# A change to a kernel

A Trainium2 kernel in raw Bass. Each change is traced through the code before it is run; then its result is given, and at the end why.

## The inputs

From the reference program:

~~~python
D_MODEL = 2048
BATCH = 1
SEQ = 256
DEPTH = 2
CHUNK = 64
N_MIXERS = 2
N_ATTN_LAYERS = (DEPTH + 1) // 2
N_CONV_LAYERS = DEPTH // 2
HEAD_DIM = 64
N_Q_HEADS = D_MODEL // HEAD_DIM
N_KV_HEADS = 8
GROUPS = N_Q_HEADS // N_KV_HEADS
WINDOW = 128
WINDOW_CHUNKS = WINDOW // CHUNK
ROPE_THETA = 500000.0
ROT_DIM = HEAD_DIM // 4
ROT_HALF = ROT_DIM // 2
CONV_WIDTH = 31
D_FF = 5632
FFN_CONV_WIDTH = 3
LN_EPS = 1e-5
ALPHA = (2.0 * DEPTH) ** 0.25
BETA = (8.0 * DEPTH) ** -0.25
kernel_name = "hybrid_swa_sink_conformer_convffn_deepnorm"
_drawn_inputs = setup_inputs
def setup_inputs(seed: int = 0) -> dict:
    key = jax.random.key(seed)
    ks = jax.random.split(key, 20)
    f32 = jnp.float32
    d, hd = D_MODEL, N_Q_HEADS * HEAD_DIM
    kvd = N_KV_HEADS * HEAD_DIM
    def nrm(k, shape, scale):
        return jax.random.normal(k, shape, f32) * scale
    return {
        "x": jax.random.normal(ks[0], (BATCH, SEQ, d), f32),
        "attn_wq": nrm(ks[1], (N_ATTN_LAYERS, d, hd), d ** -0.5),
        "attn_wk": nrm(ks[2], (N_ATTN_LAYERS, d, kvd), d ** -0.5),
        "attn_wv": nrm(ks[3], (N_ATTN_LAYERS, d, kvd), d ** -0.5 * BETA),
        "attn_wo": nrm(ks[4], (N_ATTN_LAYERS, hd, d), hd ** -0.5 * BETA),
        "attn_sinks": nrm(ks[5], (N_ATTN_LAYERS, N_Q_HEADS), 0.5),
        "conv_w_in": nrm(ks[6], (N_CONV_LAYERS, d, 2 * d), d ** -0.5),
        "conv_dw": nrm(ks[7], (N_CONV_LAYERS, CONV_WIDTH, d), CONV_WIDTH ** -0.5),
        "conv_norm_g": 1.0 + nrm(ks[8], (N_CONV_LAYERS, d), 0.02),
        "conv_norm_b": nrm(ks[9], (N_CONV_LAYERS, d), 0.02),
        "conv_w_out": nrm(ks[10], (N_CONV_LAYERS, d, d), d ** -0.5 * BETA),
        "ffn_w_up": nrm(ks[11], (DEPTH, d, 2 * D_FF), d ** -0.5),
        "ffn_dw": nrm(ks[12], (DEPTH, FFN_CONV_WIDTH, 2 * D_FF), FFN_CONV_WIDTH ** -0.5),
        "ffn_w_down": nrm(ks[13], (DEPTH, D_FF, d), D_FF ** -0.5 * BETA),
        "norm_g": 1.0 + nrm(ks[14], (DEPTH, 2, d), 0.02),
        "norm_b": nrm(ks[15], (DEPTH, 2, d), 0.02),
    }
def setup_inputs(seed=0):
    import zlib
    import numpy as np
    out = dict(_drawn_inputs(seed))
    spreads = {}
    factors = {'attn_sinks': 199.414,
     'conv_norm_g': 69.848,
     'conv_norm_b': 67.961,
     'attn_wq': 3.494,
     'attn_wk': 3.481,
     'attn_wv': 2.712,
     'attn_wo': 2.69}
    for name, (base, spread) in spreads.items():
        noise = np.random.default_rng([zlib.crc32(name.encode()), seed]).standard_normal(out[name].shape)
        drawn = base * np.exp(spread * noise) if base else spread * noise
        out[name] = __import__('jax').numpy.asarray(drawn.astype(out[name].dtype))
    for name, factor in factors.items():
        out[name] = (out[name] * factor).astype(out[name].dtype)
    return out
~~~

## The kernel

This version passes the check below. Parts that the changes do not touch are left out, as marked.

~~~python
from contextlib import ExitStack
import numpy as np
import concourse.bass as bass
from concourse import mybir
ACT = mybir.ActivationFunctionType
ALU = mybir.AluOpType
AX = mybir.AxisListType
F32 = mybir.dt.float32
F32R = mybir.dt.float32r
P = 128
T = 256
TT = T // P
D = 2048
KD = D // P
F = 5632
KF = F // P
# ... lines 17 to 21 left out
CHUNK = 64
# ... lines 23 to 30 left out
BANK = 512
SBUF_START = 16512
RING = 4
CE = 1024
HALF = D // 2
AB = 4
BEGUN_TAPS = 2
ACT_TAPS = [4] * (D // P - 2) + [6, 6]
PE_TAPS = [0] * (D // P - 2) + [5, 12]
# ... lines 40 to 50 stand in the diff
                         ("down0", F * D), ("w_in", D * 2 * D), ("w_out", D * D), ("up1", D * 2 * F),
                         ("down1", F * D)):
    TURN[_name] = _t
    _t += _elements // (P * CE * RING)
TURNS = _t
def broadcast_rows(vector, n=P):
    return bass.AP(tensor=vector.tensor, offset=vector.offset, ap=[[0, n]] + [list(d) for d in vector.ap[1:]])
def trunk(nc, x_in, wq, wk, wv, wo, sinks, w_in, conv_dw, conv_g, conv_b, w_out, w_up, ffn_dw, w_down,
          norm_g, norm_b, rope, out):
    with ExitStack() as ctx:
# ... lines 61 to 76 left out
        HT_AT = place[0]
        hT = put("hT", [P, KF, 2 * T], F32R)
        RING_AT = place[0]
        raw = put("raw", [P, RING, CE], F32)
        w_hi = put("w_hi", [P, RING, CE], F32R)
        w_lo = put("w_lo", [P, RING, CE], F32R)
# ... lines 83 to 95 left out
        TURNED_AT = place[0]
# ... lines 97 to 127 left out
        products = at("products", [P, max(ACT_TAPS), T], F32, HT_AT + 16384)
# ... lines 129 to 133 left out
        sums_hi = at("sums_hi", [P, 3, BANK], F32R, TURNED_AT + 6144)
        sums_lo = at("sums_lo", [P, 3, BANK], F32R, TURNED_AT + 12288)
# ... lines 136 to 141 left out
        hi_ready, lo_ready, chunks_done = sem("hi_ready"), sem("lo_ready"), sem("chunks_done")
# ... lines 143 to 150 left out
        rows_landed = [sem(f"rows_landed{i}") for i in range(4)]
# ... lines 152 to 159 left out
        def load(sp, turn, slot, sources):
            if not (isinstance(turn, int) and turn == 0):
                sp.wait_ge(lo_ready, turn * RING + (slot + 1 - RING))
            for i, source in enumerate(sources):
# ... lines 164 to 166 left out
                sp.dma_start(to, source).then_inc(raw_landed[slot], 16)
        def round_hi(a, turn, slot):
            a.wait_ge(raw_landed[slot], turn * 32 + 32)
            if not (isinstance(turn, int) and turn == 0):
                a.wait_ge(chunks_done, turn * RING + (slot + 1 - RING))
            nc.scalar.activation(w_hi[:, slot, :], raw[:, slot, :], ACT.Copy).then_inc(hi_ready, 1)
        def take_lo(v, turn, slot):
            v.wait_ge(hi_ready, turn * RING + (slot + 1))
            v.tensor_tensor(w_lo[:, slot, :], raw[:, slot, :], w_hi[:, slot, :].bitcast(F32),
                                    ALU.subtract).then_inc(lo_ready, 1)
        SPLIT = {}
        def splits(eng, turn, slots=range(RING)):
            for s in slots:
                (round_hi if eng is SPLIT["act"] else take_lo)(eng, turn, s)
        def split_turns(eng, first, n):
            if n == 1:
                splits(eng, first)
# ... lines 184 to 190 stand in the diff
                    bank_free(n)
                if n == len(parts) // 2 and middle is not None:
                    middle()
                for j, (k, col) in enumerate(products):
                    hi = src[:, k, tok * P:(tok + 1) * P]
                    lo = src[:, k, T + tok * P:T + (tok + 1) * P]
                    wh = w_hi[:, slot, col:col + BANK]
                    wl = w_lo[:, slot, col:col + BANK]
# ... lines 199 to 205 stand in the diff
        def product(bank, k, slot, src, first, last):
            tok, n = bank // 2, bank % 2
            hi = src[:, k, tok * P:(tok + 1) * P]
            lo = src[:, k, T + tok * P:T + (tok + 1) * P]
            wh = w_hi[:, slot, n * BANK:(n + 1) * BANK]
            wl = w_lo[:, slot, n * BANK:(n + 1) * BANK]
            nc.tensor.matmul(ps[:, bank, :], hi, wh, start=first, stop=False)
            nc.tensor.matmul(ps[:, bank, :], hi, wl, start=False, stop=False)
            return nc.tensor.matmul(ps[:, bank, :], lo, wh, start=False, stop=last)
        def four_parts(k):
            return [(tok * 2 + n, tok, [(k, n * BANK)]) for tok in range(TT) for n in range(2)]
        def source_wait(pe, src_ready, k):
            if src_ready is not None and src_ready[1][k] > 0:
                pe.wait_ge(src_ready[0], src_ready[1][k])
        def half_end(pe, name, src, kt, h, done, src_ready, order):
            for bank, k in order:
                if bank == 0:
                    source_wait(pe, src_ready, k)
                    pe.wait_ge(lo_ready, h * kt + (TURN[name] * RING + k + 1))
                mm = product(bank, k, k % RING, src, False, k == kt - 1)
                if bank == 3:
                    mm.then_inc(chunks_done, 1)
                elif k == kt - 1:
                    mm.then_inc(done, 1)
        def one_half(pe, name, src, kt, h, free, done, src_ready=None, first=0):
            for k in range(first, kt - RING):
                source_wait(pe, src_ready, k)
                rows_chunk(pe, h * (kt // RING) + (TURN[name] + k // RING), k % RING, src, four_parts(k), k == 0,
                           False, lambda b: pe.wait_ge(free, h * (b + 1) + 1))
            end = range(kt - RING, kt)
            order = [(bank, k) for bank in (0, 1) for k in end[:-1]] + [(bank, end[-1]) for bank in (0, 1)]
            order += [(bank, end[0]) for bank in (2, 3)] + [(bank, k) for bank in (2, 3) for k in end[1:]]
            half_end(pe, name, src, kt, h, done, src_ready, order)
        def form_product(form, buffer, wh, wl, bank, first, last):
            hi, lo = forms_hi[:, buffer, form], forms_lo[:, buffer, form]
# ... lines 241 to 247 stand in the diff
            pe.wait_ge(forms_split, n + 1)
            if first:
# ... lines 250 to 284 stand in the diff
                for w, of, ready in ((w_hi, 0, hi), (w_lo, 0, None), (w_hi, T, lo)):
                    if w is w_lo:
                        pe.wait_ge(lo_ready, TURN[name] * RING + 1)
                    for kk in range(2):
                        if ready is not None:
                            pe.wait_ge(ready, kk + 1)
                        for m in range(4):
                            col = (m // 2) * 512 + kk * 256 + (m % 2) * P
                            mm = nc.tensor.matmul(ps[:, m, of:of + T], w[:, 0, col:col + P], xT[:, kk, of:of + T],
                                                  start=(ready is hi and kk == 0), stop=False, skip_group_check=True)
                mm.then_inc(chunks_done, 1)
            def group(pair, b, before=None):
                for j in range(KD // 2):
                    slot = j % RING
                    turn = pair * 4 + (TURN[name] + 2 * b + j // RING)
# ... lines 300 to 306 left out
                    pe.wait_ge(lo_ready, turn * RING + (slot + 1))
                    for m in range(4):
                        for kk in range(2):
                            k = 2 * j + kk
                            bank = 4 * b + m
# ... lines 312 to 322 left out
                    mm.then_inc(chunks_done, 1)
# ... lines 324 to 334 left out
        def in_loads(sp):
            v = w_in[0].rearrange("(k p) (s c) -> p k s c", p=P, s=2)
            with sp.Fori(0, KD) as u:
                for q in range(RING):
                    load(sp, u + TURN["w_in"], q, [v[:, 4 * q:4 * q + 4, side, bass.ds(u * P, P)]
                                                   for side in range(2)])
        def half_loads(sp, name, kt):
            with sp.Fori(0, 2) as h:
                for k in range(kt):
                    v = w_view[name]
                    load(sp, h * (kt // RING) + (TURN[name] + k // RING), k % RING,
                         [v[:, k, bass.ds(h * HALF + n * BANK, BANK)] for n in range(2)])
        def down_loads(sp, l):
            n, first = KF // RING, TURN[f"down{l}"]
            def turn_loads(h, turn, r):
                for s in range(RING):
                    rowsv = w_down[l][bass.ds(r * (RING * P) + s * P, P), h * HALF:(h + 1) * HALF]
# ... lines 352 to 361 stand in the diff
            for i, v in enumerate((norm_g, norm_b)):
                eng.dma_start(rows[:, i, columns], broadcast_rows(v[n // 2, n % 2:n % 2 + 1, columns])
# ... lines 364 to 372 stand in the diff
                self.bank_done = sem(f"bank_done{n}")
                self.summed = sem(f"summed{n}")
                self.stats = sem(f"stats{n}")
# ... lines 376 to 382 left out
        norms = [Norm(n) for n in range(4)]
        res = sem("residual")
        shift_made, centred_a = sem("shift_made"), sem("centred_a")
        class Group:
            def __init__(self, n):
                self.free = sem(f"acc_free{n}")
# ... lines 389 to 399 left out
        sums_rounded, sums_split, pair_done = sem("sums_rounded"), sem("sums_split"), sem("pair_done")
        first_kept, corrected = sem("first_kept"), sem("corrected")
# ... lines 402 to 408 left out
        def ffn_act(a, l, g, b, t0, as_forms):
            s = ffn[l]
            turn = g * 2 + t0
            a.wait_ge(chunks_done, (turn + 2) * RING)
            for side in range(2):
                a.wait_ge(s.free, g * 2 + (side + 1 + 2))
                nc.scalar.activation(cross[:, side], ps[:, 4 * b + 2 * side:4 * b + 2 * side + 2, T:2 * T],
                                     ACT.Copy).then_inc(s.cross, 1)
            splits(a, turn + 2, [3])
            splits(a, turn + 3, [0])
            a.wait_ge(s.taps, (g + 1) * NT + 1)
            a.wait_ge(s.gated, g + 1)
            nc.scalar.activation(act[:], conv[:, 0], ACT.Silu).then_inc(s.act, 1)
            splits(a, turn + 3, [1])
            if not as_forms:
                a.wait_ge(s.gated, g + 2)
                nc.scalar.activation(hT[:, bass.ds(g * 2, 2), 0:T], up[:, 0], ACT.Copy).then_inc(s.hi, 1)
            splits(a, turn + 3, [2, 3])
            splits(a, turn + 4, [0, 1, 2])
        def add_cross(v, s, g, b):
            for side in range(2):
                v.wait_ge(s.cross, g * 2 + (side + 1))
# ... lines 431 to 437 stand in the diff
            v.wait_ge(s.lo, g + 1)
            v.wait_ge(s.taps, g * NT + 1)
            add_cross(v, s, g, b)
            splits(v, turn + 2, [3])
            tiles = [(side, m) for side in range(2) for m in range(2)]
            for j in range(FW):
                for n, (side, m) in enumerate(tiles):
                    tap = ffn_taps[:, l, FW - 1 - j, bass.ds(g * 2 + (side * KF + m), 1)]
                    if j == 0:
                        v.wait_ge(s.free, g * 2 + (side + 1 + 4))
                        if n == 0:
                            v.wait_ge(s.act, g + 1)
                            v.wait_ge(s.gated, g + 1)
                        nc.vector.tensor_scalar(conv[:, side, m], up[:, side, m], tap, None, ALU.mult
                                                ).then_inc(s.taps, 1)
                    else:
                        v.wait_ge(s.taps, g * NT + (4 * j - 2 + n))
                        nc.vector.scalar_tensor_tensor(
                            out=conv[:, side, m, j:T], in0=up[:, side, m, 0:T - j], scalar=tap,
                            in1=conv[:, side, m, j:T], op0=ALU.mult, op1=ALU.add).then_inc(s.taps, 1)
            splits(v, turn + 3, [0])
            v.wait_ge(s.act, g + 2)
            v.wait_ge(s.taps, (g + 1) * NT + 1)
            if as_forms:
                make_forms(v, l, g, turn)
            else:
                nc.vector.tensor_tensor(up[:, 0], act[:], conv[:, 1], ALU.mult).then_inc(s.gated, 1)
                splits(v, turn + 3, [1])
                v.wait_ge(s.gated, g + 2)
                v.wait_ge(s.hi, g + 2)
                h = hT[:, bass.ds(g * 2, 2), :]
# ... lines 469 to 475 stand in the diff
                return forms[:, bass.ds(g * 8 + i, n), :]
            nc.vector.tensor_tensor(form(0, 2), act[:, :, 0:P], conv[:, 1, :, 0:P], ALU.mult).then_inc(s.hi, 1)
            nc.vector.tensor_tensor(form(6, 2), act[:, :, P:T], conv[:, 1, :, P:T], ALU.mult).then_inc(s.gated, 1)
# ... lines 479 to 483 left out
            v.wait_ge(formed[l], g + (-2 * FORMS_FROM))
            nc.vector.tensor_tensor(form(4), form(1), form(2), ALU.subtract).then_inc(formed[l], 1)
            v.wait_ge(formed[l], g + (1 - 2 * FORMS_FROM))
# ... lines 487 to 513 left out
        def tile_glu(v, u):
            v.wait_ge(sigmoids, u + 1)
            v.wait_ge(chunks_done, (TURN["w_in"] + u + 1) * RING)
# ... lines 517 to 520 left out
        def tile_taps(v, u, between=None, ahead=None):
            o, n, count, last = conv_out[:, u], DVE_TAPS[u], sum(DVE_TAPS[:u]) + u, [0, 0]
# ... lines 523 to 525 left out
            for j in range(n):
                i = j % 2
                if j == add_at:
# ... lines 529 to 531 left out
                    v.wait_ge(taps, last[1 - i])
                    nc.vector.tensor_tensor(halves[1 - i], added[:], halves[1 - i], ALU.add).then_inc(taps, 1)
                    count += 1
                    last[1 - i] = count
                    if between is not None:
                        between()
                if last[i]:
                    v.wait_ge(taps, last[i])
# ... lines 540 to 543 left out
                last[i] = count
            v.wait_ge(taps, count)
            nc.vector.tensor_tensor(o, o, halves[n % 2], ALU.add).then_inc(part_sum, 1)
        def tile_sum(v, u):
            o = conv_out[:, u]
            v.wait_ge(part_sum, u + 1)
# ... lines 550 to 557 stand in the diff
            s = norms[n]
            tok, c = b // 2, h * 2 + b % 2
            cols = x[:, tok, c * BANK:(c + 1) * BANK]
            bank_complete(v, s, name, kt, h, b)
            if n % 2 == 1 and h == 1:
                v.wait_ge(corrected, (n + 1) * CORRECTIONS + 1)
# ... lines 564 to 567 left out
        def stat(v, s, h, b):
            tok, c = b // 2, h * 2 + b % 2
            v.wait_ge(s.summed, 4 * h + b + 2)
            nc.vector.bn_stats(stats[:, tok, c, :], x[:, tok, c * BANK:(c + 1) * BANK]).then_inc(s.stats, 1)
# ... lines 572 to 598 left out
        def centre(v, n, tok, c, columns=slice(0, BANK)):
            cols = x[:, tok, c * BANK + columns.start:c * BANK + columns.stop]
            nc.vector.tensor_scalar(cols, cols, mv[:, tok, 0:1], rstd[:, 0, tok:tok + 1],
                                    ALU.subtract, ALU.mult).then_inc(norms[n].centred, 1)
        def shift_first(a, n):
            a.wait_ge(norms[n].small, TOK_STEPS)
# ... lines 605 to 634 left out
        def turn_job(pe, bank, j, toks=range(TT)):
# ... lines 636 to 641 left out
        def affine(eng, n, j, pair=range(2)):
            s = norms[n]
            eng.wait_ge(s.turned, j + 1)
            if j >= 2:
                eng.wait_ge(s.hi, j)
                eng.wait_ge(s.lo, j)
            for kk in pair:
                k = 2 * j + kk
                src = ps[:, 4 + j % 4, kk * T:(kk + 1) * T]
                gain, bias = norm_cols[:, n, k:k + 1], norm_cols[:, 4 + n, k:k + 1]
                to = turned[:, j % 2, kk]
                if j % 2:
                    nc.vector.tensor_scalar(to, src, gain, bias, ALU.mult, ALU.add).then_inc(s.affine_v, 1)
                else:
                    nc.scalar.activation(to, src, ACT.Identity, bias=bias, scale=gain).then_inc(s.affine_a, 1)
        def low(v, n, j, pair=slice(0, 2)):
            s = norms[n]
            if j == 0:
                v.wait_ge(s.affine_a, pair.stop)
            v.wait_ge(s.hi, j + pair.stop if j == 0 else j + 2)
            ks = slice(2 * j + pair.start, 2 * j + pair.stop)
            hi = xT[:, ks, 0:T].bitcast(F32)
            nc.vector.tensor_tensor(xT[:, ks, T:2 * T], turned[:, j % 2, pair], hi, ALU.subtract).then_inc(s.lo, 1)
        def high(a, n, j, pair=slice(0, 2)):
            s = norms[n]
            a.wait_ge((s.affine_a, s.affine_v)[j % 2], 2 * (j // 2) + pair.stop)
            nc.scalar.activation(xT[:, 2 * j + pair.start:2 * j + pair.stop, 0:T], turned[:, j % 2, pair], ACT.Copy
                                 ).then_inc(s.hi, 1)
        def turn_act(a, n, between):
            a.wait_ge(norms[n].turned, 1)
            for k in range(2):
                nc.scalar.activation(xT[:, k, 0:T], ps[:, 4, k * T:(k + 1) * T], ACT.Identity,
                                     bias=norm_cols[:, 4 + n, k:k + 1], scale=norm_cols[:, n, k:k + 1]
                                     ).then_inc(norms[n].hi, 1)
            affine(a, n, 0)
            for j in range(1, KD // 2):
                if j % 2 == 0:
                    affine(a, n, j)
                high(a, n, j)
                between(j)
# ... lines 682 to 689 stand in the diff
                                               in1=rows[:, 0, c * BANK:(c + 1) * BANK], op0=ALU.mult, op1=ALU.mult
                                               ).then_inc(res, 1)
            for tok in range(TT):
                cols = x[:, tok, c * BANK:(c + 1) * BANK]
                v.wait_ge(res, n * 16 + 4 * c + tok + 1)
                nc.vector.tensor_tensor(cols, cols, rows[:, 1, c * BANK:(c + 1) * BANK], ALU.add
                                        ).then_inc(res, 1)
        def out_phase(eng, after_half, update=None):
            n = KD // RING
            for h in range(2):
                first = TURN["w_out"] + h * n
                if h == 1:
                    turn = first + 1
                    if update is not None:
# ... lines 704 to 707 left out
                        eng.wait_ge(res, 2 * 16)
# ... lines 709 to 711 left out
        def forms_act(a, l, turn, r, i):
            splits(a, turn, [0, 1])
            if r > FORMS_FROM + 1:
                a.wait_ge(pair_done, i - 1)
            elif i >= 2:
                a.wait_ge(pair_done, i)
# ... lines 718 to 723 left out
            if i >= 1:
                a.wait_ge(pair_done, i)
            a.wait_ge(sums_made, 3 * (i + 1))
            nc.scalar.activation(sums_hi[:], sums[:], ACT.Copy).then_inc(sums_rounded, 1)
# ... lines 728 to 748 left out
        def keep_first(a, i):
            a.wait_ge(pair_done, (i + 1) * N_FORMS)
            a.wait_ge(sums_split, (i + 1) * N_FORMS)
            nc.scalar.activation(sums[:, 0], ps[:, 4, :], ACT.Copy).then_inc(first_kept, 1)
        def correct(v, l, h):
# ... lines 754 to 758 left out
            at_ = i * CORRECTIONS + 1
            def onto(to, part, op, first):
# ... lines 761 to 764 left out
                step.then_inc(corrected, 1)
            v.wait_ge(pair_done, (i + 1) * N_FORMS)
            v.wait_ge(sums_split, (i + 1) * N_FORMS)
            if h == 0:
                v.wait_ge(norms[2 * l + 1].summed, 5)
# ... lines 770 to 772 left out
            nc.vector.tensor_tensor(sums[:, 0], r6, sums[:, 0], ALU.subtract).then_inc(corrected, 1)
            onto(x11, p1, ALU.add, True)
            v.wait_ge(corrected, at_ + 1)
            nc.vector.tensor_tensor(sums[:, 1], r5, sums[:, 0], ALU.add).then_inc(corrected, 1)
            onto(x21, sums[:, 0], ALU.subtract, True)
            v.wait_ge(corrected, at_ + 3)
            onto(x12, sums[:, 1], ALU.add, True)
            onto(x22, sums[:, 1], ALU.add, True)
            v.wait_ge(corrected, at_ + 4)
            onto(x21, p7, ALU.add, False)
            v.wait_ge(corrected, at_ + 6)
            onto(x22, p7, ALU.subtract, False)
        def down_phase(eng, l, after_half, update=None):
            n = KF // RING
            for h in range(2):
                first, i = TURN[f"down{l}"] + h * n, 2 * l + h
# ... lines 789 to 826 stand in the diff
        sc_done, mx_done, neg_max, sink_shift = sem("sc_done"), sem("mx_done"), sem("neg_max"), sem("sink_shift")
        exp_done, den_step, norm_done = sem("exp_done"), sem("den_step"), sem("norm_done")
        pT_turned, pT_ready, o_done, o_hi, o_lo = (sem("pT_turned"), sem("pT_ready"), sem("o_done"), sem("o_hi"),
# ... lines 830 to 834 left out
        CORE = TURN["wq"] * RING + KD
        def in_half(h, u):
            return HALF_UNITS * h <= u < HALF_UNITS * (h + 1)
        def slots(h):
            at_, found = 2, []
# ... lines 840 to 878 left out
        def _(sp):
            def kv_load(name, j):
                load(sp, TURN[name] + j // RING, j % RING, [w_view[name][:, 2 * j + kk, :] for kk in range(2)])
            def x_load(i):
                for tok in range(TT):
                    cols = slice(i * BANK if i else T, (i + 1) * BANK)
                    sp.dma_start(x[:, tok, cols], x_in[0, tok * P:(tok + 1) * P, cols]).then_inc(x_landed[i], 16)
# ... lines 886 to 904 left out
            for tok, c in ((0, 0), (0, 1), (1, 0), (1, 1), (0, 2), (1, 2), (1, 3), (0, 3)):
                sp.wait_ge((first_out, second_out)[tok], c + 1)
                if (tok, c) == (0, 3):
                    sp.wait_ge(second_out, 5)
                sp.dma_start(out[0, tok * P:(tok + 1) * P, c * BANK:(c + 1) * BANK],
                             x[:, tok, c * BANK:(c + 1) * BANK]).then_inc(stored, 16)
            sp.wait_ge(stored, 16 * 4 * TT)
        @block.gpsimd
        def _(pool):
# ... lines 914 to 935 left out
            def first_low(n, name):
                turn = TURN[name]
                pool.wait_ge(lo_ready, turn * RING)
                for slot in range(2):
                    pool.wait_ge(hi_ready, turn * RING + slot + 1)
                    nc.gpsimd.tensor_tensor(w_lo[:, slot, :], raw[:, slot, :], w_hi[:, slot, :].bitcast(F32),
                                            ALU.subtract).then_inc(lo_ready, 1)
# ... lines 943 to 946 left out
            pool.wait_ge(norms[1].lo, KD // 2 + 1)
            pool.wait_ge(lo_ready, (first + 1) * RING)
            def w_in_lows(turn, slots=range(RING)):
                for slot in slots:
                    pool.wait_ge(hi_ready, turn * RING + (slot + 1))
                    nc.gpsimd.tensor_tensor(w_lo[:, slot, :], raw[:, slot, :], w_hi[:, slot, :].bitcast(F32),
                                            ALU.subtract).then_inc(lo_ready, 1)
# ... lines 954 to 963 left out
            for i in range(2):
# ... lines 965 to 972 left out
                nc.gpsimd.tensor_tensor(added[:], products[:, 0], products[:, 1], ALU.add).then_inc(products_added, 1)
# ... lines 974 to 978 left out
            for i, v in enumerate((norm_g, norm_b)):
                for c in range(4):
                    cols = slice(c * BANK, (c + 1) * BANK)
                    pool.wait_ge(chunks_done, (TURN["down1"] + KF // RING + 1 + 4 * i + c) * RING)
                    pool.dma_start(rows[:, i, cols], broadcast_rows(v[1, 1:2, cols])).then_inc(rows_landed[3], 16)
            pool.wait_ge(rows_landed[3], 128)
# ... lines 985 to 993 left out
        def _(a):
# ... lines 995 to 1008 left out
            for t in range(2, TURN["wq"] + 1):
                if t == TURN["wq"]:
                    splits(a, t, range(RING - 1))
                    for tok in range(TT):
                        if tok == 0:
                            a.wait_ge(kv_bank_done, 2)
                        else:
                            a.wait_ge(chunks_done, TURN["wq"] * RING)
                        nc.scalar.activation(v_tok[:, tok], ps[:, 2 + tok, :], ACT.Copy).then_inc(v_copied, 1)
                    splits(a, t, [RING - 1])
                else:
                    splits(a, t)
                    if t == TURN["wv"]:
                        for tok in range(TT):
                            if tok == 0:
                                a.wait_ge(kv_bank_done, 1)
                            else:
                                a.wait_ge(chunks_done, TURN["wv"] * RING)
# ... lines 1027 to 1034 left out
            def q_out(h, b):
# ... lines 1036 to 1038 left out
                else:
                    a.wait_ge(chunks_done, TURN["wq"] * RING + KD * (h + 1))
# ... lines 1041 to 1069 left out
            at_ = CORE
            for h in range(2):
# ... lines 1072 to 1080 left out
                at_ = start + 5
                for u, chunks in slots(h):
# ... lines 1083 to 1087 left out
                    at_ = start + chunks[-1] + 4
# ... lines 1089 to 1097 left out
            def norm_act(n):
                def after(h, turn):
# ... lines 1100 to 1104 left out
                    if n == 3:
                        a.wait_ge(rows_landed[3], 128)
                        for c, past in enumerate((2, 1, 8, 3)):
                            a.wait_ge(corrected, 3 * CORRECTIONS + 1 + past)
# ... lines 1109 to 1139 left out
            def ffn_phase(l):
                t0 = TURN[f"up{l}"]
                splits(a, t0 + 1, [RING - 1])
                splits(a, t0 + 2, range(RING - 1))
# ... lines 1144 to 1150 stand in the diff
            for u in range(KD - 1):
                tile_sigmoid(a, u)
                splits(a, TURN["w_in"] + u + 1, [RING - 1])
                tile_products(a, u)
# ... lines 1155 to 1163 left out
            a.wait_ge(chunks_done, TURN["w_out"] * RING)
            load_rows(a, 1, slice(0, D))
            root(a, c_small, c_std, slice(0, TT), TT)
            nc.scalar.preload_act_table(ACT.Silu)
            for i, ks in enumerate(S_STEPS):
# ... lines 1169 to 1171 left out
                at_ = 2 * (i % 2)
# ... lines 1173 to 1190 left out
        def _(v):
# ... lines 1192 to 1276 left out
            at_ = CORE
            for h in range(2):
# ... lines 1279 to 1285 left out
                at_ = start + 4
                for u, chunks in slots(h):
# ... lines 1288 to 1302 left out
                    at_ = start + chunks[-1] + 3
            heads_low(len(UNITS) - 1)
            los(at_, CORE + 2 * KD)
            def norm_dve(n, name, kt, free=None):
# ... lines 1307 to 1309 left out
                def after(h, turn):
# ... lines 1311 to 1341 left out
                    if n < 3:
                        v.wait_ge(s.summed, 9)
                        v.sem_inc(free, 2)
# ... lines 1345 to 1358 left out
                    v.wait_ge(lo_ready, turn * RING + 2)
# ... lines 1360 to 1383 left out
                    v.sem_inc(free, 2)
                return after
            after_wo = norm_dve(0, "wo", KD, ffn[0].free)
# ... lines 1387 to 1401 stand in the diff
            def c_stat(i):
                tok, c, tiles = C_TURNED[i]
                v.wait_ge(c_turned, i + 1)
# ... lines 1405 to 1447 left out
            for i, ks in enumerate(S_STEPS):
# ... lines 1449 to 1452 left out
                at_, h = 2 * (i % 2), hT[:, ks[0]:ks[-1] + 1]
                nc.vector.tensor_tensor(h[:, :, T:2 * T], silu_out[:, at_:at_ + len(ks)], h[:, :, 0:T].bitcast(F32),
                                        ALU.subtract).then_inc(s_lo, 1)
                for chunk in w_out_chunks(i):
                    if chunk == 2:
                        v.wait_ge(lo_ready, TURN["w_out"] * RING + 2)
                    if chunk >= 2:
                        take_lo(v, TURN["w_out"] + chunk // RING, chunk % RING)
            for c in range(2):
# ... lines 1462 to 1468 stand in the diff
                nc.vector.scalar_tensor_tensor(out=x[:, 1, cols], in0=ps[:, c, :], scalar=rstd[:, 0, 1:2],
                                               in1=rows[:, 1, cols], op0=ALU.mult, op1=ALU.add
                                               ).then_inc(second_out, 1)
            down_phase(v, 1, norm_dve(3, "down1", KF), lambda c: residual_piece(v, 2, c))
            v.wait_ge(rows_landed[3], 128)
            v.wait_ge(gain_kept, 4)
            for c in range(4):
                cols = slice(c * BANK, (c + 1) * BANK)
# ... lines 1477 to 1489 left out
        def _(pe):
# ... lines 1491 to 1503 left out
            def first_kv_chunk():
# ... lines 1505 to 1513 left out
                mm.then_inc(chunks_done, 1)
            for i, name in enumerate(("wk", "wv")):
                for j in range(KD // 2):
# ... lines 1517 to 1522 left out
                    parts = [(2 * i + tok, tok, [(2 * j, 0), (2 * j + 1, BANK)]) for tok in range(TT)]
# ... lines 1524 to 1560 left out
            def key_range(i, e, t, upper):
                at_ = t * P - CHUNK + CHUNK * upper
# ... lines 1563 to 1565 left out
            def score_pair(u):
# ... lines 1567 to 1571 left out
                for g in range(GR):
                    for e in range(2):
                        for upper in range(2):
                            o = ps[64 * upper:64 * upper + 64, 4 + e, g * P:(g + 1) * P]
                            at_ = t * P + CHUNK * upper
# ... lines 1577 to 1619 left out
            def wq_chunk(h, k, middle=None):
                rows_chunk(pe, TURN["wq"] + h * (KD // RING) + k // RING, k % RING, xT, four_parts(k), k == 0,
                           k == KD - 1, lambda b: pe.wait_ge(copied, TT + h * (b + 1)), q_bank_done, middle)
            def wo_chunk(k, middle=None):
                source_wait(pe, (o_lo, HEADS), k)
                rows_chunk(pe, TURN["wo"] + k // RING, k % RING, hT, four_parts(k), k == 0, False,
                           lambda b: pe.wait_ge(copied, TT + 4 + b + 1), None, middle)
# ... lines 1627 to 1638 left out
            def banks_free(free):
                return lambda g, b: pe.wait_ge(free, g * 2 + 2)
            turn_first(pe, 0)
            groups(pe, "up0", KF // 2, turn_pe(pe, 0), banks_free(ffn[0].free), norms[0].hi, norms[0].lo)
            pe.wait_ge(ffn[0].free, 4 + KF - 2)
# ... lines 1644 to 1668 left out
            def unit_products(u, q, sides):
                pe.wait_ge(lo_ready, (TURN["w_in"] + u) * RING + q + 1)
# ... lines 1671 to 1678 left out
            def first_unit_products(q):
# ... lines 1680 to 1683 left out
                for ready, of_w, of_x in ((norms[1].hi, "hi", "hi"), (None, "lo", "hi"), (norms[1].lo, "hi", "lo")):
                    if ready is None:
                        pe.wait_ge(lo_ready, TURN["w_in"] * RING + 1)
# ... lines 1687 to 1707 left out
            for u in range(KD):
# ... lines 1709 to 1715 left out
                if u == 0:
                    for q in range(RING):
                        first_unit_products(q).then_inc(chunks_done, 1)
                else:
                    for q in range(RING):
                        unit_products(u, q, (1, 0)).then_inc(chunks_done, 1)
# ... lines 1722 to 1788 left out
~~~

## The check

Each version is built for the chip and then run in the instruction-level simulator with its race detector on. The run must end, and the outputs must be finite and agree with the reference within bounds. A version can fail by a data race, a semaphore race, a deadlock, NaN or inf, wrong values, a read of memory that it has not written, or a refusal by the build. The simulator fills memory that was never written with NaN and refuses most reads of bytes that still belong to an earlier tile.

## Change 1, to the kernel above

~~~diff
--- before.py
+++ after.py
@@ -40,11 +40,11 @@
 DVE_TAPS = [CW - BEGUN_TAPS - a - p for a, p in zip(ACT_TAPS, PE_TAPS)]
 BEHIND_GLU = 6
 HALF_UNITS = NKV * TT // 2
-FORMS_FROM, FORMS_TO = 3, 10
+FORMS_FROM, FORMS_TO = 3, 11
 N_FORMS = FORMS_TO - FORMS_FROM
 CORRECTIONS = 8
-ORDER = [list(range(KF // RING)), [0, 1] + list(range(FORMS_FROM, FORMS_TO)) + [2, FORMS_TO]]
-FORM_RANGES = [(0, FORMS_FROM), (FORMS_FROM, FORMS_TO), (FORMS_TO, KF // RING)]
+ORDER = [list(range(KF // RING)), [0] + list(range(FORMS_FROM, FORMS_TO)) + [1, 2]]
+FORM_RANGES = [(0, FORMS_FROM), (FORMS_FROM, FORMS_TO - 1), (FORMS_TO - 1, FORMS_TO)]
 TURN = {}
 _t = 0
 for _name, _elements in (("wk", D * KVD), ("wv", D * KVD), ("wq", D * D), ("wo", D * D), ("up0", D * 2 * F),
@@ -184,7 +184,7 @@
             elif n > 1:
                 with eng.Fori(0, n) as r:
                     splits(eng, r + first)
-        def rows_chunk(pe, turn, slot, src, parts, first, last, bank_free=None, bank_done=None, middle=None):
+        def rows_chunk(pe, turn, slot, src, parts, first, last, bank_free=None, bank_done=None, middle=None, closes=None):
             pe.wait_ge(lo_ready, turn * RING + (slot + 1))
             for n, (bank, tok, products) in enumerate(parts):
                 if first and bank_free is not None:
@@ -199,7 +199,7 @@
                     nc.tensor.matmul(ps[:, bank, :], hi, wh, start=(first and j == 0), stop=False)
                     nc.tensor.matmul(ps[:, bank, :], hi, wl, start=False, stop=False)
                     mm = nc.tensor.matmul(ps[:, bank, :], lo, wh, start=False,
-                                          stop=(last and j == len(products) - 1))
+                                          stop=((last or bank == closes) and j == len(products) - 1))
                 if last and n < len(parts) - 1:
                     mm.then_inc(bank_done, 1)
             mm.then_inc(chunks_done, 1)
@@ -241,7 +241,7 @@
             nc.tensor.matmul(ps[:, bank, :], hi, wh, start=first, stop=False)
             nc.tensor.matmul(ps[:, bank, :], hi, wl, start=False, stop=False)
             return nc.tensor.matmul(ps[:, bank, :], lo, wh, start=False, stop=last)
-        def form_pair(pe, l, h, r):
+        def form_pair(pe, l, h, r, done=None):
             n, buffer = (2 * l + h) * N_FORMS + r - FORMS_FROM, r % 2
             first, last = r == FORMS_FROM, r == FORMS_TO - 1
             chunks = h * KF + (TURN[f"down{l}"] + ORDER[h].index(r)) * RING
@@ -250,35 +250,47 @@
                 pe.wait_ge(ffn[l].free, 4 + KF)
                 pe.wait_ge(corrected, (2 * l + h) * CORRECTIONS + 1)
             pe.wait_ge(lo_ready, chunks + 3)
-            form_product(0, buffer, w_hi[:, 2, 0:BANK], w_lo[:, 2, 0:BANK], 0, False, False)
-            form_product(5, buffer, w_hi[:, 2, BANK:CE], w_lo[:, 2, BANK:CE], 1, False, False
+            form_product(0, buffer, w_hi[:, 2, 0:BANK], w_lo[:, 2, 0:BANK], 0, False, done is not None)
+            form_product(5, buffer, w_hi[:, 2, BANK:CE], w_lo[:, 2, BANK:CE], 1, False, done is not None
                          ).then_inc(chunks_done, 1)
             pe.wait_ge(lo_ready, chunks + 4)
-            form_product(1, buffer, w_hi[:, 3, 0:BANK], w_lo[:, 3, 0:BANK], 4, first, last)
+            mm = form_product(1, buffer, w_hi[:, 3, 0:BANK], w_lo[:, 3, 0:BANK], 4, first, last)
+            if done is not None:
+                mm.then_inc(done, 2)
             form_product(3, buffer, w_hi[:, 3, BANK:CE], w_lo[:, 3, BANK:CE], 6, first, last
                          ).then_inc(chunks_done, 1)
             pe.wait_ge(sums_split, n + 1)
             form_product(2, buffer, sums_hi[:, 0], sums_lo[:, 0], 7, first, last)
             form_product(4, buffer, sums_hi[:, 1], sums_lo[:, 1], 5, first, last)
-            form_product(6, buffer, sums_hi[:, 2], sums_lo[:, 2], 2, False, False).then_inc(pair_done, 1)
+            form_product(6, buffer, sums_hi[:, 2], sums_lo[:, 2], 2, False, done is not None).then_inc(pair_done, 1)
         def down(pe, l, free, done):
             name = f"down{l}"
             for h in range(2):
                 src_ready = (ffn[l].lo, FFN_STEP) if h == 0 else None
-                for t, r in enumerate(ORDER[h][:-1]):
+                for t, r in enumerate(ORDER[h]):
+                    if h == 1 and t == KF // RING - 1:
+                        break
                     for slot in range(RING):
                         if FORMS_FROM <= r < FORMS_TO and slot >= 2:
                             if slot == 2:
-                                form_pair(pe, l, h, r)
+                                form_pair(pe, l, h, r, done if h == 0 and t == KF // RING - 1 else None)
                             continue
                         k = r * RING + slot
                         source_wait(pe, src_ready, k)
                         rows_chunk(pe, h * (KF // RING) + (TURN[name] + t), slot, hT, four_parts(k), k == 0,
-                                   False, lambda b: pe.wait_ge(free, h * (b + 1) + 1))
-                end = range(KF - RING, KF)
-                order = [(bank, k) for bank in (0, 1) for k in end[:-1]] + [(bank, end[-1]) for bank in (0, 1)]
-                order += [(bank, end[0]) for bank in (2, 3)] + [(bank, k) for bank in (2, 3) for k in end[1:]]
-                half_end(pe, name, hT, KF, h, done, src_ready, order)
+                                   False, lambda b: pe.wait_ge(free, h * (b + 1) + 1),
+                                   closes=3 if h == 0 and k == KF - RING + 1 else None)
+            end, at_ = range(4 * ORDER[1][-1], 4 * ORDER[1][-1] + RING), (TURN[name] + 2 * (KF // RING) - 1) * RING
+            order = [(bank, k) for bank in (0, 1) for k in end[:-1]] + [(bank, end[-1]) for bank in (0, 1)]
+            order += [(bank, end[0]) for bank in (2, 3)] + [(bank, k) for bank in (2, 3) for k in end[1:]]
+            for bank, k in order:
+                if bank == 0:
+                    pe.wait_ge(lo_ready, at_ + k % RING + 1)
+                mm = product(bank, k, k % RING, hT, False, k == end[-1])
+                if bank == 3:
+                    mm.then_inc(chunks_done, 1)
+                elif k == end[-1]:
+                    mm.then_inc(done, 1)
         def groups(pe, name, n_groups, before, start, hi, lo):
             def first_chunk(hi, lo):
                 pe.wait_ge(hi_ready, TURN[name] * RING + 1)
@@ -352,10 +364,9 @@
                     load(sp, turn, s, [rowsv[:, i * BANK:(i + 1) * BANK] for i in range(2)])
             with sp.Fori(0, n) as r:
                 turn_loads(0, r + first, r)
-            with sp.Fori(0, 2) as r:
-                turn_loads(1, r + (first + n), r)
+            turn_loads(1, first + n, 0)
             with sp.Fori(FORMS_FROM, FORMS_TO) as r:
-                turn_loads(1, r + (first + n - 1), r)
+                turn_loads(1, r + (first + n + 1 - FORMS_FROM), r)
             for r in ORDER[1][-2:]:
                 turn_loads(1, first + n + ORDER[1].index(r), r)
         def load_rows(eng, n, columns):
@@ -364,9 +375,7 @@
                               ).then_inc(rows_landed[n], 16)
         def load_down_rows(pool, n, name):
             pool.wait_ge(chunks_done, TURN[name] * RING)
-            load_rows(pool, n, slice(0, HALF))
-            pool.wait_ge(chunks_done, (TURN[name] + FORMS_FROM + 1) * RING)
-            load_rows(pool, n, slice(HALF, D))
+            load_rows(pool, n, slice(0, D))
         class Norm:
             def __init__(self, n):
                 self.n = n
@@ -431,7 +440,7 @@
                 nc.vector.tensor_tensor(up[:, side], cross[:, side],
                                         ps[:, 4 * b + 2 * side:4 * b + 2 * side + 2, 0:T], ALU.add
                                         ).then_inc(s.free, 1)
-        def ffn_dve(v, l, g, b, t0, as_forms):
+        def ffn_dve(v, l, g, b, t0, as_forms, update=None):
             turn = g * 2 + t0
             s = ffn[l]
             v.wait_ge(s.hi, g + 1)
@@ -469,7 +478,10 @@
                 nc.vector.tensor_tensor(h[:, :, T:2 * T], up[:, 0], h[:, :, 0:T].bitcast(F32), ALU.subtract
                                         ).then_inc(s.lo, 1)
             splits(v, turn + 3, [2, 3])
-            splits(v, turn + 4, [0, 1, 2])
+            for slot in range(3):
+                splits(v, turn + 4, [slot])
+                if update is not None:
+                    update(slot)
         def make_forms(v, l, g, turn):
             s = ffn[l]
             def form(i, n=1):
@@ -550,8 +562,13 @@
             v.wait_ge(pe_taps_done, u - KD + 3)
             nc.vector.tensor_tensor(o, o, ps[:, u - KD + 2, 0:T], ALU.add).then_inc(tile_done, 1)
         def bank_complete(v, s, name, kt, h, b):
-            if b < 3:
-                v.wait_ge(s.bank_done, 3 * h + b + 1)
+            if s.n % 2 == 1 and h == 0:
+                if b < 2:
+                    v.wait_ge(s.bank_done, 2)
+                else:
+                    v.wait_ge(pair_done, s.n * N_FORMS)
+            elif b < 3:
+                v.wait_ge(s.bank_done, (2 if s.n % 2 == 1 else 3 * h) + b + 1)
             else:
                 v.wait_ge(chunks_done, TURN[name] * RING + kt * (h + 1))
         def add_bank(v, n, name, kt, h, b):
@@ -682,8 +699,6 @@
         def residual_piece(v, n, c):
             if c == 0:
                 v.wait_ge(rows_landed[n], 32)
-            if c == 2 and n != 1:
-                v.wait_ge(rows_landed[n], 64)
             for tok in range(TT):
                 cols = x[:, tok, c * BANK:(c + 1) * BANK]
                 nc.vector.scalar_tensor_tensor(out=cols, in0=cols, scalar=-0.5,
@@ -789,38 +804,26 @@
                 if h == 0:
                     splits(eng, first + 2, [3])
                     if update is not None:
-                        update(0)
-                        update(1)
+                        update(3)
                 elif update is None:
                     keep_first(eng, i - 1)
-                    splits(eng, first + 1)
                 else:
-                    s = norms[2 * l + 1]
-                    splits(eng, first + 1, [0])
                     correct(eng, l, 0)
-                    splits(eng, first + 1, [1])
-                    eng.wait_ge(corrected, 2 * l * CORRECTIONS + CORRECTIONS + 1)
-                    for b in range(4):
-                        stat(eng, s, 0, b)
-                    splits(eng, first + 1, [2, 3])
                 for r in range(FORMS_FROM, FORMS_TO):
                     (forms_act if update is None else forms_dve)(eng, l, first + ORDER[h].index(r), r,
                                                                  i * N_FORMS + r - FORMS_FROM)
-                turn = first + ORDER[h].index(FORMS_TO - 1) + 1
-                if h == 0 and update is not None:
-                    splits(eng, turn, [0])
-                    update(2)
-                    splits(eng, turn, [1, 2, 3])
-                    update(3)
-                elif h == 0:
-                    splits(eng, turn)
-                else:
+                if h == 1:
+                    turn = first + n - 2
                     splits(eng, turn)
                     if update is None:
                         keep_first(eng, i)
                     else:
                         correct(eng, l, 1)
                     splits(eng, turn + 1)
+                    if update is not None:
+                        eng.wait_ge(corrected, (2 * l + 1) * CORRECTIONS + 1)
+                        for b in range(4):
+                            stat(eng, norms[2 * l + 1], 0, b)
                 after_half(h, first + n)
         rotated, qk_turned, qk_ready = sem("rotated"), sem("qk_turned"), sem("qk_ready")
         rot_step, copied = sem("rot_step"), sem("copied")
@@ -1144,7 +1147,7 @@
                 for of, to in FORM_RANGES:
                     with a.Fori(of, to) as pair:
                         for b in range(2):
-                            ffn_act(a, l, pair * 2 + b, b, t0, of == FORMS_FROM and b == 1)
+                            ffn_act(a, l, pair * 2 + b, b, t0, of >= FORMS_FROM and b == 1)
             ffn_phase(0)
             down_phase(a, 0, norm_act(1))
             a.wait_ge(chunks_done, TURN["w_in"] * RING)
@@ -1387,15 +1390,16 @@
             after_wo(0, TURN["wo"] + KD // RING)
             split_turns(v, TURN["wo"] + KD // RING + 1, KD // RING - 1)
             after_wo(1, TURN["wo"] + 2 * KD // RING)
-            def ffn_phase(l):
+            def ffn_phase(l, update):
                 t0 = TURN[f"up{l}"]
                 splits(v, t0 + 1, [RING - 1])
                 splits(v, t0 + 2, range(RING - 1))
                 for of, to in FORM_RANGES:
                     with v.Fori(of, to) as pair:
                         for b in range(2):
-                            ffn_dve(v, l, pair * 2 + b, b, t0, of == FORMS_FROM and b == 1)
-            ffn_phase(0)
+                            ffn_dve(v, l, pair * 2 + b, b, t0, of >= FORMS_FROM and b == 1,
+                                    update if of == FORMS_TO - 1 and b == 1 else None)
+            ffn_phase(0, lambda c: residual_piece(v, 0, c))
             down_phase(v, 0, norm_dve(1, "down0", KF, in_free), lambda c: residual_piece(v, 0, c))
             nc.vector.memset(glu[:, :, 0:CW - 1], 0.0).then_inc(pads_made, 1)
             v.wait_ge(pads_made, 1)
@@ -1462,7 +1466,7 @@
                 residual_piece(v, 1, c)
             v.wait_ge(res, 16 + 8)
             out_phase(v, norm_dve(2, "w_out", KD, ffn[1].free), lambda c: residual_piece(v, 1, c))
-            ffn_phase(1)
+            ffn_phase(1, lambda c: residual_piece(v, 2, c))
             def finish(c):
                 cols = slice(c * BANK, (c + 1) * BANK)
                 v.wait_ge(res, 3 * 16 + c + 1)
~~~

### Trace

1. Hunks in order.
   - Constants: `FORMS_TO` 10→11, `N_FORMS` 8, `ORDER[1]` = [0,3..10,1,2], `FORM_RANGES` = (0,3),(3,10),(10,11).
   - `rows_chunk`: new `closes`, a stop flag for one bank.
   - `form_pair`: `done` closes banks 0, 1, 2 and increments `bank_done` by 2.
   - `down`: half 0 ends on a form pair; half 1 has its own bank-ordered end.
   - `down_loads`: turn order of half 1.
   - `load_down_rows`: one load of `rows` instead of two.
   - `ffn_dve`: `update(slot)` between the last splits.
   - `bank_complete`: new waits for norms 1 and 3 in half 0.
   - `residual_piece`: the wait for 64 is removed.
   - `down_phase`: updates, stats and splits move.
   - `ffn_phase` on both engines: the forms condition, and the update callbacks.

2. Turns. KF is 44, so there are 11 turns per half. `ORDER[1]` has 1+8+2 = 11 entries, each of 0..10 once. Loads in half 1: r=0 goes to first+11; r=3 to 3+first+11+1-3 = first+12, position 1; r=10 to first+19, position 8; r=1 and r=2 to positions 9 and 10. PE uses `TURN + 11 + t` for the same r, and `form_pair` uses `ORDER[h].index(r)`. Loads and use agree.

3. Does every chunk get split exactly once? In half 0 the FFN tail covers down turn 2 slots 0..2 (g=21 gives turn+4 = t0+46 = down+2), `down_phase` covers slot 3, and the forms cover turns 3..10. In half 1, position 0 falls to `after_half(0, first+n)`, as it did before, since the old code resumed at first+1. Positions 1..8 are forms, 9 is `first + n - 2`, and 10 is `turn + 1`. ACT and DVE take the same list, so there is no gap and no repeat.

4. Half-0 accumulation. At r=10, slots 0 and 1 are plain chunks k=40 and 41. Bank 3 gets nothing from the forms, and `closes=3` holds at KF-RING+1 = 41, its last write. Banks 0, 1 and 2 close in forms 0, 5 and 6 of the same pair. Banks 4..7 close through `last`, r == 10. In half 1, k=0 starts banks 0..3 again behind `free`, and the end loop stops all four at k=11. `end` is 8..11, slots 0..3, and `at_` is (TURN+21)*4, the last turn. Each group has one start and one stop.

5. Can a reader see an unfinished bank? The increment of 2 is on form 1 (bank 4), issued after forms 0 and 5. The Trainium skill's page "TensorE: Matmul & The Clock Gate" states that matmuls complete in program order, so `bank_done >= 2` covers banks 0 and 1. PE is then writing 6, 7, 5 and 2, none of which is read yet. Banks 2 and 3 wait on `pair_done`: for norm 1, 1*8, the eighth pair; for norm 3, 24 = 16 from layer 0 plus 8. In half 1 the increments take `bank_done` to 3, 4, 5, and the waits are 2+b+1 = 3, 4, 5. Bank 3 waits on `chunks_done` at kt*2. These counts match.

6. Is an increment of 2 on a matmul legal? The Trainium skill's overview says that compute semaphores increment by 1. The printed code has `v.sem_inc(free, 2)`, which is a different instruction and does not settle it. Nothing printed gives a builder refusal of a larger immediate, and DMA uses 16 through the same call. This stays as residual risk.

7. `chunks_done` in turn 10 of half 0: two from the plain chunks, one from form 5, one from form 3, four in all. In the half-1 end, bank 3 gives one for each of k=8..11. Ring reuse is sound: the slot 2 and 3 weights are last read directly by forms 5 and 3, and later forms read the sums.

8. Forms for r=10. On both engines g=20 has b=0 and stays plain; g=21 has b=1 and makes forms. Index `g * 8 + i` reaches 168+7 = 175, and 44 tiles of 512 floats hold 176 blocks of 128, which fits if `forms` is laid over `hT`; that declaration is left out. `formed` waits are g-6 = 15 and up: seven earlier form groups precede it, consistent with two increments each. ACT drops its `hi` increment where DVE's form(0,2) supplies one. The remaining increments of `make_forms` are left out but were already generic in g.

9. Form buffers across halves. r=10 uses buffer 0 and r=3 buffer 1. In half 1, r=3 has i=8 and waits for `pair_done` 8; r=4 has i=9 and waits for 9, which PE supplies from r=3 alone. Both users of the buffers are finished, and the waits form no cycle.

10. The correction moved directly before the forms, and the wait on `corrected` after it is gone. Could `forms_dve` overwrite `sums` while `correct` still reads it? Increments run: sums0, x11, sums1, x21, x12, x22, x21, x22. The last step is preceded by a wait for `at_ + 6`, after every reader of `sums`. The last step reads p7 and x22 only. PE restarts banks 4..7 in half 1 after `corrected` (2l+1)*8+1, the end of that correction. This hazard is covered.

11. `keep_first` on ACT needs pairs and `sums_split` of the finished half, both delivered without anything from `after_half(0)`. PE's half-1 chunk 0 needs only the added banks and position 0's splits. No engine waits on work queued behind itself.

12. Stats. Four half-0 stats now run after `correct(l,1)`, with a wait for (2l+1)*8+1, which is the end of `correct(l,0)`. They read half-0 columns, while the second correction changes half-1 columns. They still precede `after_half(1)`, so the stats count keeps its order. `add_bank` in half 1 waits (n+1)*8+1 = 17 or 33, the end of both corrections.

13. Updates in the FFN loop. The call is only in the one-trip range (10,11), b=1. `res` waits n*16+4c+tok+1 hold for order 0, 1, 2, then 3 in `down_phase`. Norm 0 is used for l=0 and norm 2 for l=1 in both places.

14. Does DVE block for ever on `rows_landed[n] >= 32`? The pool needs `chunks_done` at TURN[down]*4. ACT's cross copy for g=21 itself waits for (t0+44)*4, the same value, so PE has already reached it without help from the update. The two DMAs give 16+16 = 32, the full count. No 64 is needed by any printed line.

15. Does the earlier load of columns HALF..D hit live bytes? The old second load waited four down turns. The first-half columns lie interleaved with these in `rows[:, i, columns]` and already landed at the early point. Reuse of norm 1's rows is finished before up1. The placement of `rows` is left out, so an overlay of only its upper columns cannot be excluded. Norm 3's row loads start once down1 turns 0 to 11 are done; DVE's split for turn 11, in `after_half(0)`, follows `update(3)`, which protects the reads.

16. Weighing. The new counts, bank closings, split coverage and wait chains all agree. The riskiest new access is the DVE read of banks 0 and 1 while the last pair still runs; it is closed by `mm.then_inc(done, 2)` on form 1. Remaining doubt lies in the hidden `rows` placement and the increment of 2. The forecast is that the version passes.

Verdict before the run: it passes the check (chance of passing: 77 in 100).

### Result

The version passed the check. It also gave the right result on a Trainium2 chip.

## Why change 1 passed

A near version failed with a semaphore race:

~~~text
SemaphoreRace: DVE (I-6173) waits for semaphore $128 rows_landed0 >= 32, which can be met by Pool (I-1550) (incremented it to 16), Pool (I-1551) (incremented it to 32) and also by Pool (I-1552) (incremented it to 48), Pool (I-1553) (incremented it to 64): on hardware the wait may pass after either.
~~~

From that version to this one (the hunks that bear on the fault; 5 others are left out):

~~~diff
--- before.py
+++ after.py
@@ -375,6 +376,5 @@
         def load_down_rows(pool, n, name):
             pool.wait_ge(chunks_done, TURN[name] * RING)
-            load_rows(pool, n, slice(0, HALF))
-            load_rows(pool, n, slice(HALF, D))
+            load_rows(pool, n, slice(0, D))
         class Norm:
             def __init__(self, n):
@@ -700,6 +700,4 @@
             if c == 0:
                 v.wait_ge(rows_landed[n], 32)
-            if c == 2 and n != 1:
-                v.wait_ge(rows_landed[n], 64)
             for tok in range(TT):
                 cols = x[:, tok, c * BANK:(c + 1) * BANK]
~~~

The easiest place to break was the wait ahead of the first residual piece, now moved into the FFN tail: `v.wait_ge(rows_landed[n], 32)`. `load_down_rows` now calls `load_rows(pool, n, slice(0, D))`, one DMA for the gain and one for the bias, 16 each. So 32 is the full count, and the wait covers every column that `residual_piece` reads.

The near version issued both column halves back to back, four DMAs. Its message names them: Pool I-1550 and I-1551 bring `rows_landed0` to 32, I-1552 and I-1553 to 64, and DVE I-6173 waits for 32. The rule is in the message and in the Trainium skill's DMA page: DMAs in flight on one semaphore can fill each other's counts, so 32 does not prove that the first two landed.

The kernel before the change had four DMAs too. There the second pair waited for `(TURN[name] + FORMS_FROM + 1) * RING`; those chunks need DVE splits queued after `update(0)`, hence after its wait for 32.

Five other hunks differ between the near version and this one and are not printed. The message names only the `rows_landed0` wait and the four DMAs, and the separate effect of those hunks is not run.

The trace in hindsight. The forecast was right. Step 14 decides it: "The two DMAs give 16+16 = 32, the full count", with no 64 needed. It does not spell out that four DMAs in flight would make 32 ambiguous, and step 16 ranks another access as riskiest, the read of banks 0 and 1. The pass, on the chip as well, settles step 6's doubt about `mm.then_inc(done, 2)` for this kernel. It also shows no harm from the earlier load in step 15, whose `rows` placement is left out. Step 8 leaned on the unprinted `forms` layout and the rest of `make_forms`.

To carry over. When a change drops the wait between DMA groups that share a semaphore, or moves the consumer's wait, check that each threshold counts every DMA on it that is ordered neither after that wait nor after the increments which the wait counts.
